# A change to a kernel

A Trainium2 kernel in Tile. Each change is traced through the code before it is run; then its result is given, and at the end why.

## The inputs

From the reference program:

~~~python
D_MODEL = 1024
BATCH = 1
SEQ = 256
DEPTH = 2
N_BRANCH = 4
HEAD_DIM = 64
BRANCH_WIDTH = D_MODEL // N_BRANCH
N_HEADS = BRANCH_WIDTH // HEAD_DIM
NORM_EPS = 1e-6
RW_DECAY_LORA = 64
RW_AAA_LORA = 64
RW_GATE_LORA = 128
RW_DECAY_SCALE = 0.606531
RW_LN_EPS = 64e-5
SB_BLOCK = 128
RET_CHUNK = 128
RET_GN_EPS = 1e-5
ROPE_BASE = 10000.0
CONV_WIDTH = 31
CONV_LN_EPS = 1e-5
D_FF = 2816
N_EXPERTS = 8
TOP_K = 2
D_FF_EXPERT = 1408
MOE_BLOCK = 256
RW_IN = 3 * BRANCH_WIDTH + RW_DECAY_LORA + RW_AAA_LORA + RW_GATE_LORA
SB_IN = 3 * BRANCH_WIDTH
RET_IN = 4 * BRANCH_WIDTH
CONV_IN = 2 * BRANCH_WIDTH
N_IN = RW_IN + SB_IN + RET_IN + CONV_IN
MIX_SPLITS = [RW_IN, RW_IN + SB_IN, RW_IN + SB_IN + RET_IN]
RW_SPLITS = [BRANCH_WIDTH, 2 * BRANCH_WIDTH, 3 * BRANCH_WIDTH,
             3 * BRANCH_WIDTH + RW_DECAY_LORA, 3 * BRANCH_WIDTH + RW_DECAY_LORA + RW_AAA_LORA]
DEPTH_2 = 1
N_HEADS_2 = 8
N_KV_GROUPS = 2
GROUP_SIZE = N_HEADS_2 // N_KV_GROUPS
CMP_STRIDE = 16
def setup_inputs(seed=0):
    out = dict(first_inputs(seed))
    for name, value in second_inputs(seed + 1).items():
        if name != "x":
            out[name + "_2"] = value
    return out
def setup_inputs(seed=0):
    import zlib
    import numpy as np
    out = dict(_drawn_inputs(seed))
    spreads = {}
    factors = {'rw_w2': 3.013,
     'rw_k_k': 15.136,
     'rw_ln_b': 8.0,
     'sb_q_norm': 3.072,
     'sb_k_norm': 2.737,
     'conv_b': 7.087,
     'conv_ln_b': 8.0,
     'q_norm_gain_2': 8.0,
     'k_norm_gain_2': 8.0,
     'cmp_b1_2': 8.0,
     'lru_ba_2': 64.0,
     'lru_bx_2': 45.236,
     'rel_bias_2': 5.845}
    for name, (base, spread) in spreads.items():
        noise = np.random.default_rng([zlib.crc32(name.encode()), seed]).standard_normal(out[name].shape)
        drawn = base * np.exp(spread * noise) if base else spread * noise
        out[name] = __import__('jax').numpy.asarray(drawn.astype(out[name].dtype))
    for name, factor in factors.items():
        out[name] = (out[name] * factor).astype(out[name].dtype)
    return out
~~~

## The kernel

This version passes the check below. Parts that the changes do not touch are left out, as marked.

~~~python
import math
from contextlib import ExitStack
import numpy as np
import concourse.bass as bass
import concourse.tile as tile
from concourse import mybir
F32 = mybir.dt.float32
F32R = mybir.dt.float32r
I32 = mybir.dt.int32
AF = mybir.ActivationFunctionType
OP = mybir.AluOpType
AX = mybir.AxisListType
PSUM = bass.MemoryType.PSUM
DRAM = bass.MemoryType.DRAM
P = 128
T = 256
LL = (0, 512)
PLACES = {
    "mix0": (("decay", 192), ("keys", 238), ("ret s", 623), ("ret v", 632), ("ret t", 740), ("solve", 753), ("turn", 764), ("state 2", 800),
             ("state 3", 810), ("conv n", 861), ("stick q", 915), ("stick s", 936), ("out", 955), ("stick c", 1002)),
    "mix1": (("decay", 192), ("keys", 246), ("ret s", 623), ("ret v", 632), ("ret t", 740), ("solve", 753), ("turn", 764), ("state 2", 800),
             ("state 3", 810), ("conv n", 861), ("stick q", 915), ("stick s", 936), ("out", 955), ("stick c", 1002)),
    "ffn": (("sums", 66), ("factor", 104)),
# ... lines 24 to 29 stand in the diff
_C = {}
def _constants():
    s = np.arange(P)[:, None]
    t = np.arange(P)[None, :]
    f = np.float32
    same = (s // 64) == (t // 64)
    lt = (s < t).astype(f)
# ... lines 37 to 59 left out
    mix["gs"] = (np.exp(-pos * lg) * 0.125).reshape(P, 8)
# ... lines 61 to 83 left out
    line = np.zeros((33, 384), f)
# ... lines 85 to 92 left out
def build(tc, I, out, dbg=None, upto=99):
    nc = tc.nc
    V, S, G = nc.vector, nc.scalar, nc.gpsimd
    dma = nc.sync.dma_start
    es = ExitStack()
    nosync = mybir.DependencyInfo(mybir.DependencyClass.NoSync, mybir.DependencyReason.DATA)
    def dump(name, ap):
        if dbg is not None and name in dbg:
            nc.gpsimd.dma_start(out=dbg[name], in_=ap)
    cp = es.enter_context(tc.tile_pool(name="cp", bufs=1))
    wp = es.enter_context(tc.tile_pool(name="wp", bufs=4))
    pp = es.enter_context(tc.tile_pool(name="pp", bufs=4, space=PSUM))
    dp = es.enter_context(tc.tile_pool(name="dp", bufs=1, space=DRAM))
    marks, prods, named = {}, [], [None]
    class Recorded:
        def __getattr__(self, name):
            def call(*a, **k):
                i = getattr(nc.tensor, name)(*a, **k)
                if named[0]:
                    marks[named[0]], named[0] = i, None
# ... lines 113 to 115 left out
    def mark(k):
        named[0] = k
    def placed(stage):
        for k, f in PLACES.get(stage, ()):
            tc.add_manual_dep(marks[k].ins, prods[f].ins.name, nosync, reason="filled")
        marks.clear()
        prods.clear()
# ... lines 123 to 125 left out
    def mm(b, ap, lhsT, rhs, start=True, stop=True, chain=False):
        i = TE.matmul(ap, lhsT, rhs, start=start, stop=stop, skip_group_check=True)
        if chain:
            k = id(b)
            if k in last_in and last_in[k][0] is b:
                tc.add_manual_dep(i.ins, last_in[k][1].ins.name, nosync, reason="bank order")
            last_in[k] = (b, i)
        return i
    ap_ = es.enter_context(tc.tile_pool(name="acts", bufs=1))
    ctile = {}
    late = {}
# ... lines 137 to 150 left out
    def loaded_rows(pool, items, name, eng, hold=lambda i: i):
        n = sum(r for _, _, r in items)
        rows = pool.tile([P, P], F32, name=name + "r", tag=name + "r", bufs=1)
        if n < P:
            hold(V.memset(rows, 0.0))
        o, where = 0, {}
        for key, src, r in items:
            where[key] = (o, r)
            if src.shape[-1] == 64:
                for hf in range(2):
                    eng.dma_start(out=rows[o:o + r, hf * 64:hf * 64 + 64], in_=src)
# ... lines 162 to 165 left out
    def turned_columns(loaded, hold=lambda i: i):
        rows, n, where, name = loaded
        ps = bank("mm")
        hold(TE.transpose(ps[:, :P], rows, ident))
        cols = cp.tile([P, 2, n], F32, name=name)
        hold(V.tensor_copy(out=cols[:, 0], in_=ps[:, :n]))
        V.tensor_scalar(cols[:, 1], ps[:, :n], 0.5, None, op0=OP.mult)
        def get(k, l=0, of=1, half=0):
            a, r = where[k]
            r //= of
            return cols[:, half, a + l * r:a + (l + 1) * r]
        return get
    def split(src, hi, lo):
        S.copy(out=hi, in_=src)
        V.tensor_sub(out=lo, in0=src, in1=hi)
    def wsplit(raw, k, n, perm=False):
        with tc.high_priority(offset=HP[0]):
            return wsplit_(raw, k, n, perm)
    HP = [0, 0]
    more = {"pool": None, "raw": 0, "split": 0, "few": 0, "lead": 0}
    turn = {"raw": 0, "split": 0}
    lead = {"n": 0, "ops": (), "hold": (), "late": None}
    behind = []
    def slot(kind, shapes):
# ... lines 190 to 193 left out
        at = min(more["lead"], own)
# ... lines 195 to 198 left out
    def spare(pool, raw, split_, lead=0):
        more.update(pool=pool, raw=raw, split=split_, few=0, lead=lead)
        turn.update(raw=0, split=0)
    def wsplit_(raw, k, n, perm):
# ... lines 203 to 205 left out
        if perm:
            for g in range(2):
# ... lines 208 to 210 left out
                for kk in range(k):
                    a = S.copy(out=hv[:, kk], in_=src[:, kk])
                    i = V.tensor_sub(out=ov[:, kk], in0=src[:, kk], in1=hv[:, kk])
            late["perm"] = a, i
        else:
            a = S.copy(out=h, in_=raw)
            i = V.tensor_sub(out=o, in0=raw, in1=h)
            if lead["n"]:
                lead["n"] -= 1
                if lead["late"] and not lead["n"]:
                    tc.add_manual_dep(i.ins, lead["late"].ins.name, nosync, reason="choice first")
                for x, y in zip((a, i), lead["ops"]):
                    tc.add_manual_dep(x.ins, y.ins.name, nosync, reason="activations first")
                for r in lead["hold"]:
                    tc.add_manual_dep(r.ins, i.ins.name, nosync, reason="first half first")
                lead["hold"] = ()
            if behind:
                for x, y in zip((a, i), behind.pop(0) or ()):
                    tc.add_manual_dep(x.ins, y.ins.name, nosync, reason="norm first")
        return h, o
    def wload(src, k, n, rows=False, pinned=False, halves=False):
        with tc.high_priority(offset=HP[1]):
            return wload_(src, k, n, rows, pinned, halves)
    def wload_(src, k, n, rows, pinned, halves):
        raw, = slot("raw", [("raw", [P, 2048], F32)])
# ... lines 236 to 245 left out
        elif halves:
            for x in range(2):
                ks = slice(x * k // 2, (x + 1) * k // 2)
                dma(out=r[:, ks], in_=src.rearrange("(k p) n -> p k n", p=P)[:, ks])
# ... lines 250 to 254 left out
    def wstream(W, c0, cn, K, perm=False, rows=False, raw=None, pre=None):
        if raw is not None:
            h, o = wsplit(raw, K, cn, perm)
            yield 0, K, h, o
            return
        per = 2048 // cn if cn in (256, 512, 1024) else 4
        for k0 in range(0, K, per):
            kn = min(per, K - k0)
            rs = slice(k0 * P, (k0 + kn) * P)
            src = [W[rs, a:a + w] for a, w in c0] if isinstance(c0, list) else W[rs, c0:c0 + cn]
            raw = pre.pop(0) if pre else wload(src, kn, cn, rows)
            st = max(1, 1024 // cn) if cn in (256, 512, 1024) else 2
            for k1 in range(0, kn, st):
                ks = min(st, kn - k1)
                h, o = wsplit(raw[:, k1:k1 + ks], ks, cn, perm)
                yield k0 + k1, ks, h, o
    def dense(W, c0, cn, K, act, jobs, perm=False, rows=False, raw=None, pre=None):
        kth = lambda a, kc: a[kc // 2][:, kc % 2] if isinstance(a, list) else a[:, kc]
# ... lines 273 to 293 left out
        for k0, ks, h, o in wstream(W, c0, cn, K, perm, rows, raw, pre):
            for kk in range(ks):
                kc = k0 + kk
                ah, al = kth(act[0], kc), kth(act[1], kc)
                for b, isfirst, kind, off, n, ap, j in regions:
# ... lines 299 to 303 left out
                    for q, (a, m) in enumerate(ps):
# ... lines 305 to 307 left out
                        if st:
                            if isfirst:
                                first[id(b)] = i
                            else:
                                tc.add_manual_dep(i.ins, first[id(b)].ins.name, nosync, reason="bank order")
# ... lines 313 to 332 left out
        V.tensor_copy(out=rb, in_=r.unsqueeze(2).to_broadcast([P, 2, P]))
# ... lines 334 to 352 left out
        V.tensor_copy(out=rb[:w, :nt].rearrange("p a h d -> p (a h) d"), in_=r[:w].unsqueeze(2).to_broadcast([w, 2 * nt, 64]))
# ... lines 354 to 376 left out
    def norm(gain, pool, tag, bufs, room=(), ahead=400, halves=False):
        early = [], []
        sums = None
        for q in range(4):
# ... lines 381 to 385 left out
            if tag == "gth" and q < 3:
                tc.add_manual_dep(late["residuals"][q + 1].ins, i.ins.name, nosync, reason="pair by pair")
# ... lines 388 to 397 left out
            if halves and q == 1:
                for r in late["residuals"][2:]:
                    tc.add_manual_dep(r.ins, i2.ins.name, nosync, reason="first half first")
# ... lines 401 to 403 left out
        with tc.high_priority(offset=ahead):
# ... lines 405 to 407 left out
        def finish():
            for q in range(4):
                hf = room[q] if room else pool.tile([P, 2, T], F32, name="nhf", tag=tag, bufs=bufs)
# ... lines 411 to 414 left out
        late.update(early=early, rsb=rsb[:, None, :].to_broadcast([P, 2, T]), finish=finish)
# ... lines 416 to 418 left out
        V.tensor_reduce(out=st[:, 0], in_=y, axis=AX.X, op=OP.add)
        V.tensor_scalar(st[:, 0], st[:, 0], -1.0 / 64, None, op0=OP.mult)
        V.tensor_tensor(out=y, in0=y, in1=st[:, 0].unsqueeze(2).to_broadcast([P, 8, 64]), op=OP.add)
        sq = mp.tile([P, 8, 64], F32, name=nm + "sq", tag="lnsq")
        S.activation(out=sq, in_=y, func=AF.Square)
        V.tensor_reduce(out=st[:, 1], in_=sq, axis=AX.X, op=OP.add)
        r = inv_sqrt(mp, st[:, 1], 8, 1.0 / 64, eps_v, nm + "is")
        V.tensor_tensor(out=y, in0=y, in1=r.unsqueeze(2).to_broadcast([P, 8, 64]), op=OP.mult)
# ... lines 427 to 443 left out
    def mix_layer(l):
        with ExitStack() as ls_:
            mg = ls_.enter_context(tc.tile_pool(name=f"mg{l}", bufs=1, reuse_waits="tile"))
            mp = ls_.enter_context(tc.tile_pool(name=f"mix{l}", bufs=1, reuse_waits="tile"))
            W = I["w_in"][l]
# ... lines 449 to 513 left out
            kk = t2("kk")
# ... lines 515 to 552 left out
            def solve(j):
# ... lines 554 to 613 left out
                for ci, c in enumerate(chunks):
                    b_ = bank()
                    for o0 in (0, 256):
                        for h in range(4):
                            b, r0 = h // 2, (h % 2) * 64
                            x_ = br[c, j, h * 64:(h + 1) * 64] if o0 == 0 else aq[c, h]
                            mm(b_, b_[r0:r0 + 64, o0 + b * 64:o0 + (b + 1) * 64], mu_[c, h, 0:64], x_, chain=True)
                    for b in range(2):
                        for lhs, rhs, s0 in ((br, mu_, True), (kr, vr, False)):
                            for par in range(2):
                                h, r0 = 2 * b + par, par * 64
                                hs = slice(h * 64, (h + 1) * 64)
                                x_ = mu_[c, h, 64:128] if s0 else vr[c, j, hs]
# ... lines 627 to 746 left out
            def stick():
                gq = mp.tile([P, 1], F32, name="gq")
                V.tensor_scalar(gq, pc("sq"), 0.125, None, op0=OP.mult)
                sqs = [tmp([P, 2, T], "ssq", tg) for tg in ("kk", "bt")]
# ... lines 751 to 759 left out
                mark("stick s")
                for h in range(4):
# ... lines 762 to 769 left out
                    e = S.activation(out=tm, in_=tm, func=AF.Exp, scale=-1.0)
# ... lines 771 to 773 left out
                with tc.high_priority(offset=1000):
                    for tm in sps:
                        lns.append(S.activation(out=tm, in_=tm, func=AF.Ln, bias=1.0))
                        tc.add_manual_dep(lns[-1].ins, e.ins.name, nosync, reason="one table")
                obs = []
                mark("stick c")
                for hp in range(2):
                    for h in (2 * hp, 2 * hp + 1):
# ... lines 782 to 789 left out
                        tc.add_manual_dep(e.ins, lns[-1].ins.name, nosync, reason="one table")
# ... lines 791 to 806 left out
            def retention():
# ... lines 808 to 817 left out
                V.tensor_tensor(out=vv, in0=vv, in1=C("gs").unsqueeze(2).to_broadcast([P, 8, 64]), op=OP.mult)
                o = big().rearrange("p (a b) -> p a b", b=64)
                for hp in range(2):
                    scs = []
                    for par in range(2):
                        r0, b_, h = par * 64, bank(), 2 * hp + par
                        sc = big()[:, :384]
                        if hp == par == 0:
                            mark("ret s")
# ... lines 827 to 833 left out
                    if hp == 0:
                        mark("ret v")
                    for par in range(2):
                        h, sc = 2 * hp + par, scs[par]
                        hs = slice(h * 64, (h + 1) * 64)
                        mm(b_, b_[:, par * 64:(par + 1) * 64], sc[:, 0:P], rvr[:, 0, hs], chain=True)
                        o_ = b_[:, P + par * 64:P + (par + 1) * 64]
                        mm(b_, o_, sc[:, P:T], rvr[:, 0, hs], stop=False, chain=True)
                        mm(b_, o_, sc[:, T:384], rvr[:, 1, hs], start=False, chain=True)
# ... lines 843 to 851 left out
                mark("ret t")
# ... lines 853 to 885 left out
            gens.update(A=solve(0), B=solve(1), T=tail(), C=conv(), K=stick(), R=retention())
# ... lines 887 to 892 left out
            tc.add_manual_dep(late["yw"].ins, late["sk"].ins.name, nosync, reason="scores first")
            def gates(i):
                ths = []
                for g in range(2):
                    _, gb = dense(I["w_gate"][l, i], g * 512, 512, KC, hact, TJ)
                    for c in range(2):
                        th = mg.tile([P, 512], F32, name="gth", tag="gth", bufs=13)
                        S.activation(out=th, in_=gb[2 * c], func=AF.Tanh, scale=0.5)
# ... lines 901 to 928 left out
            for g in range(2):
# ... lines 930 to 932 left out
                for c in range(2):
                    q = 2 * g + c
                    th = mg.tile([P, 512], F32, name="gth", tag="gth", bufs=13)
                    S.activation(out=th, in_=gb[2 * c], func=AF.Tanh, scale=0.5)
# ... lines 937 to 961 left out
    def late_constants(pool, loaded):
# ... lines 963 to 966 left out
        S.activation(out=l1[:, 0], in_=pc2("lam"), func=AF.Abs)
        S.activation(out=l1[:, 0], in_=l1[:, 0], func=AF.Exp, scale=-1.0)
        V.tensor_scalar(l1[:, 1], l1[:, 0], 2.0, None, op0=OP.add)
        V.reciprocal(out=l1[:, 1], in_=l1[:, 1])
        V.tensor_tensor(out=l1[:, 0], in0=l1[:, 0], in1=l1[:, 1], op=OP.mult)
        V.tensor_tensor(out=l1[:, 1], in0=l1[:, 0], in1=l1[:, 0], op=OP.mult)
# ... lines 973 to 976 left out
        V.tensor_tensor(out=l1[:, 2], in0=l1[:, 2], in1=l1[:, 0], op=OP.mult)
# ... lines 978 to 981 left out
        late.update(pc2=pc2, spl=spl, lines=lines)
# ... lines 983 to 985 left out
        S.copy(out=lsb, in_=ps[:8, :384])
# ... lines 987 to 994 left out
                cw1[s_].append(raw)
        late["cw1"] = cw1
    def nsa_qkv(np_, W, hact):
        fl = lambda a: a.rearrange("p a b -> p (a b)")
        q = np_.tile([P, 4, T], F32, name="nq")
        k2 = np_.tile([P, 2, T], F32, name="nk2")
        vs = np_.tile([P, 2, 2, P], F32, name="nvs")
# ... lines 1002 to 1007 stand in the diff
            S.activation(out=vs[:, j, 0], in_=a3[j], func=AF.Copy, scale=late["rcol"][:, j:j + 1])
        load_cw1(np_)
        (a0, a1), _ = dense(W, [(1024, 256), (1792, 24)], 280, KC, late["early"], [("T", 0, 128), ("R", 128, 152)])
        late["finish"]()
        V.tensor_tensor(out=k2[:, 1], in0=a0, in1=late["rsb"][:, 0], op=OP.mult)
        brg = np_.tile([P, 2, 24], F32, name="brg")
        hc = np_.tile([P, 2], F32, name="hc")
        V.tensor_scalar(hc, late["rcol"], 0.5, None, op0=OP.mult)
        for j in range(2):
            S.activation(out=vs[:, j, 1], in_=a1[j][:, :128], func=AF.Copy, scale=late["rcol"][:, j:j + 1])
            S.activation(out=brg[:, j], in_=a1[j][:, 128:], func=AF.Tanh, scale=hc[:, j:j + 1])
        V.tensor_scalar(brg, brg, 0.25, 0.25, op0=OP.mult, op1=OP.add)
# ... lines 1020 to 1024 left out
    def silu_gate(np_, W, c0, hact, name, perm):
# ... lines 1026 to 1028 left out
        for c in range(2):
            th = np_.tile([P, 512], F32, name="nth", tag="nth", bufs=2)
            S.activation(out=th, in_=bk[2 * c], func=AF.Tanh, scale=0.5)
            V.scalar_tensor_tensor(fl(gn[:, 2 * c:2 * c + 2]), th, 1.0, bk[2 * c], op0=OP.add, op1=OP.mult)
        return gn
    def head_norm(np_, src, n, gains, mul):
        sq = np_.tile([P, 512], F32, name="hnsq", tag="hnsq", bufs=2)
        S.activation(out=sq[:, :n], in_=src, func=AF.Square)
        rn = head_scale(np_, sq, n, 1.0 / 64, 1e-6, "hs", "kc scale")
        for c, g_ in gains:
            V.scalar_tensor_tensor(src[:, c], src[:, c], g_, rn[:, c], op0=OP.mult, op1=OP.mult)
    def nsa(np_, q, k2, vs, ck, brg, bias, ncw2):
# ... lines 1041 to 1050 left out
        rns = head_scales(np_, sqs, 1.0 / 64, 1e-6, "hn", rbs, "scale")
        for c in range(2):
            V.scalar_tensor_tensor(srcs[c], srcs[c], gq, rns[c], op0=OP.mult, op1=OP.mult)
        for c in range(2):
            cs = slice(c * T, (c + 1) * T)
# ... lines 1056 to 1058 left out
        kc = np_.tile([P, 15], F32, name="nkc")
        for s_ in range(2):
            kk = np_.tile([P, 2, T], F32, name="nkk", tag="nkk", bufs=2)
            for g in range(2):
                src = ck[g * 64:(g + 1) * 64, s_]
                for x, y in ((S.copy(out=kk[64:128, g, 0:T - 1], in_=src[:, 1:T]), 0), (V.tensor_copy(out=kk[0:64, g], in_=src), 1)):
                    tc.add_manual_dep(x.ins, late["q splits"][y].ins.name, nosync, reason="splits first")
            bl = np_.tile([P, 16, 2, 16], F32, name="nbl", tag="nbl", bufs=2)
            G.memset(bl[:, :, :, 15:16], 0.0)
            k0 = kk[:, :, :]
            pst = k0.ap[0][0]
            pe = late["pc2"]("pe")[:, 16 * s_:16 * s_ + 16]
            for g in range(2):
                vw = bass.AP(tensor=k0.tensor, offset=k0.offset + g * T, ap=[[pst, P], [2, 16], [16, 15]])
# ... lines 1073 to 1090 left out
            w2 = ncw2[:, s_]
            b_ = bank()
            if s_ == 0:
                for g in range(2):
                    for hb in range(2):
                        mm(b_, b_[g * 64:(g + 1) * 64, 0:15], w2[:, hb], hid[:, hb, g * 16:g * 16 + 15], start=hb == 0, stop=hb == 1, chain=True)
                S.copy(out=kc, in_=b_[:, 0:15])
                head_norm(np_, kc, 15, [(slice(0, 15), late["pc2"]("kn")[:, 0:1])], None)
            else:
# ... lines 1100 to 1105 left out
                mark("cmp v")
                for hb in range(2):
                    mm(b_, b_[:, 0:64], hp_[:, hb], w2[:, hb], start=hb == 0, stop=hb == 1)
# ... lines 1109 to 1115 left out
        for j in range(2):
            js = slice(j * P, (j + 1) * P)
# ... lines 1118 to 1120 left out
            for g in range(2):
                b_ = bank()
                r0 = g * 64
                for b in range(4):
                    mm(b_, b_[:, b * 16:b * 16 + 15], q[r0:r0 + 64, b, js], kc[r0:r0 + 64])
# ... lines 1126 to 1131 left out
            V.tensor_tensor(out=cv, in0=cv, in1=bcn(st[:, 0], n), op=OP.subtract)
# ... lines 1133 to 1143 left out
            if j == 0:
                mark("cmp t")
# ... lines 1146 to 1153 left out
            for s_ in range(2):
# ... lines 1155 to 1167 left out
                for g in range(2):
# ... lines 1169 to 1178 left out
                    for kt in range(nk):
                        b_ = bank()
                        if kt == 0 and s_ == 0 and (g == 0 or j == 1):
                            mark(f"att {j}" + "b" * g)
# ... lines 1183 to 1188 left out
            for b in range(4):
                cols = slice(b * P, (b + 1) * P)
# ... lines 1191 to 1200 left out
    def lru(np_, W, hact):
# ... lines 1202 to 1217 left out
        for x, (dst, bn) in enumerate(((ra, "ba"), (ri, "bx"))):
            for c in range(2):
                b_ = bank()
                for z in range(2):
                    b = 2 * c + z
                    mm(b_, b_[:, z * T:(z + 1) * T], bd[:, x, b], uc[:, b])
                    S.activation(out=dst[:, b], in_=b_[:, z * T:(z + 1) * T], func=AF.Tanh, scale=0.5, bias=late["pc2"](bn, half=1)[:, b:b + 1])
# ... lines 1225 to 1229 left out
        V.scalar_tensor_tensor(ri, ri, 1.0, uc, op0=OP.add, op1=OP.mult)
        pad(np_, 64, "padl")
        a2 = np_.tile([P, 4, T], F32, name="la2", tag="lu")
        S.activation(out=a2, in_=ra, func=AF.Exp, scale=2.0)
        tn = np_.tile([P, 4, T], F32, name="ltn", tag="lbd")
        S.activation(out=tn, in_=ra, func=AF.Tanh, scale=-1.0)
        S.activation(out=ra, in_=ra, func=AF.Exp)
        V.scalar_tensor_tensor(tn, a2, 1.0, tn, op0=OP.add, op1=OP.mult)
        S.activation(out=tn, in_=tn, func=AF.Sqrt, scale=0.0625)
        V.tensor_tensor(out=ri, in0=ri, in1=tn, op=OP.mult)
        G.memset(ra[:, :, 0:1], 0.0)
        V.tensor_tensor_scan(fl(uc), fl(ra), fl(ri), 0.0, OP.mult, OP.add)
        yield
        return uc
    def second():
        W = I["w_in_2"]
        with ExitStack() as ss_:
            gp = ss_.enter_context(tc.tile_pool(name="sg2", bufs=1, reuse_waits="tile"))
# ... lines 1248 to 1254 stand in the diff
            ncw2 = np_.tile([P, 2, 2, 64], F32, name="ncw2")
            nc.gpsimd.dma_start(out=ncw2, in_=I["cmp_w2_2"].rearrange("s (a p) d -> p s a d", p=P))
            bd = np_.tile([P, 2, 4, P], F32, name="lbd")
            G.memset(bd, 0.0)
            for x, nm in enumerate(("lru_wa_2", "lru_wx_2")):
                for hf in range(2):
                    nc.gpsimd.dma_start(out=bd[hf * 64:(hf + 1) * 64, x, :, hf * 64:(hf + 1) * 64], in_=I[nm].rearrange("(b z) d e -> z d b e", z=2)[hf])
# ... lines 1262 to 1279 left out
            yb = box["b"]
            V.tensor_tensor(out=yb, in0=yb, in1=gl, op=OP.mult)
            ybh = np_.tile([P, 4, T], F32R, name="ybh", tag="lra")
            ybl = np_.tile([P, 4, T], F32R, name="ybl", tag="lri")
            split(yb, ybh, ybl)
# ... lines 1285 to 1290 left out
            for key, goff in (("b", 3864), ("a", 2840)):
                gate[key] = []
                for g in range(2):
                    _, gb = dense(W, goff + g * 512, 512, KC, hact, TJ)
                    for c in range(2):
                        th = gp.tile([P, 512], F32, name="g2h", tag="g2h", bufs=9)
                        S.activation(out=th, in_=gb[2 * c], func=AF.Tanh, scale=0.5)
# ... lines 1298 to 1301 left out
            for key, wname, act in (("b", "w_proj_b_2", (ybh, ybl)), ("a", "w_proj_a_2", (yah, yal))):
                for g in range(2):
                    _, bb = dense(I[wname], g * 512, 512, 4, act, TJ, rows=(key == "a"))
                    for c in range(2):
                        x_ = 2 * g + c
                        th = gate[key][x_]
                        V.scalar_tensor_tensor(th, th, 1.0, bb[2 * c], op0=OP.add, op1=OP.mult)
                        if key == "a":
                            m_ = gate["b"][x_]
                            V.tensor_tensor(out=m_, in0=m_, in1=th, op=OP.add)
                            split(m_.rearrange("p (a b) -> p a b", b=T), mh[:, 2 * x_:2 * x_ + 2], ml[:, 2 * x_:2 * x_ + 2])
            xr = np_.tile([P, 2, D], F32, name="xr", tag="nbias")
            for j in range(2):
                for hf in range(2):
                    b_ = bank()
                    for c in range(4):
                        TE.transpose(b_[:, c * P:(c + 1) * P], xT[:, hf * 4 + c, j * P:(j + 1) * P], ident)
                    S.copy(out=xr[:, j, hf * 512:(hf + 1) * 512], in_=b_)
# ... lines 1320 to 1326 left out
    def moe(gain):
        with ExitStack() as fs:
            fp = fs.enter_context(tc.tile_pool(name="moe", bufs=1, reuse_waits="tile"))
            own = 6, 2
            spare(fp, *own, 3)
            FE = 1408
            w13 = I["moe_w1"][0], I["moe_w3"][0]
            pre = [], []
            for n in range(own[0] + 2):
                c0, x, k = n // 4 * 512, n // 2 % 2, n % 2 * 4
                pre[x].append(wload(w13[x][0, k * P:(k + 4) * P, c0:c0 + 512], 4, 512, pinned=True))
            pad(fp, 448, "padx")
            xg = fp.tile([P, 2, KC, 2, P], F32R, name="xg")
            hT = fp.tile([P, KC, T], F32, name="hT", tag="y", bufs=2)
            cload("c_moe", fp, nc.gpsimd)
            rt = fp.tile([P, KC, 32], F32, name="rt")
            G.memset(rt, 0.0)
            nc.gpsimd.dma_start(out=rt[:, :, 0:8], in_=I["router"][0].rearrange("(k p) e -> p k e", p=P))
            msq = [fp.tile([P, 2, T], F32, name="msq", tag="mth", bufs=3) for _ in range(3)]
            pad(fp, 256, "padu")
            mu = fp.tile([P, 2, 11, P], F32R, name="mu")
            pad(fp, 192, "pads")
            hr = [ap_.tile([P, 2, D], F32R, name=f"hr{x}", tag=t_, bufs=1) for x, t_ in enumerate(("acth", "actl"))]
            lg = bank("mm")
            rows = [[bank() for _ in range(2)] for _ in range(2)]
            for q in range(4):
                for c in range(2):
                    k = 2 * q + c
                    S.activation(out=hT[:, k], in_=xT[:, k], func=AF.Copy, scale=gain[:, k:k + 1])
                sq = msq.pop() if msq else fp.tile([P, 2, T], F32, name="msq", tag="mth", bufs=3)
                i = V.tensor_tensor(out=sq, in0=xT[:, 2 * q:2 * q + 2], in1=xT[:, 2 * q:2 * q + 2], op=OP.mult)
                if q == 1:
                    for r in late["residuals"][2:]:
                        tc.add_manual_dep(r.ins, i.ins.name, nosync, reason="first half first")
# ... lines 1361 to 1369 left out
            with tc.high_priority(offset=400):
                part = fp.tile([P, T], F32, name="part")
# ... lines 1372 to 1376 left out
                L0, L1 = lv[:, :, 0:8], fp.tile([P, 2, 8], F32, name="L1")
                bc8 = lambda a: a.unsqueeze(2).to_broadcast([P, 2, 8])
                hot = fp.tile([P, 2, 2, 8], F32, name="hot")
                mx = fp.tile([P, 2, 2], F32, name="mx")
                t1 = fp.tile([P, 2, 8], F32, name="t1")
                ix = fp.tile([P, 2], F32, name="ix")
                for q, L in enumerate((L0, L1)):
# ... lines 1384 to 1388 left out
                    if q == 0:
                        V.scalar_tensor_tensor(L1, hot[:, q], -3e38, L0, op0=OP.mult, op1=OP.add)
                        rs = inv_sqrt(fp, lv[:, :, 8], 2, 1.0 / D, 1e-6, "mrs")
                msk = fp.tile([P, 2, 8], F32, name="msk")
# ... lines 1393 to 1398 left out
                pos = fp.tile([P, 2, 8], F32, name="pos")
                V.scalar_tensor_tensor(pos, b_[:, 0:16].rearrange("p (a b) -> p a b", b=8), 1.0, msk, op0=OP.add, op1=OP.mult)
                V.tensor_scalar(pos, pos, 1.0, None, op0=OP.subtract)
                cnt = fp.tile([P, 2, 8], F32, name="cnt")
# ... lines 1403 to 1405 left out
                cnti = fp.tile([P, 1], I32, name="cnti")
                V.tensor_copy(out=cnti, in_=cnt[:, 1, 0:1])
                for j in range(2):
                    for hf in range(2):
                        hs = slice(hf * 512, (hf + 1) * 512)
                        S.activation(out=hr[0][:, j, hs], in_=rows[j][hf], func=AF.Copy, scale=rs[:, j:j + 1])
                        i = V.scalar_tensor_tensor(hr[1][:, j, hs], rows[j][hf], rs[:, j:j + 1], hr[0][:, j, hs], op0=OP.mult, op1=OP.subtract)
                        tc.add_manual_dep(i.ins, picked.ins.name, nosync, reason="choice first")
            g12 = fp.tile([P, 2, 2], F32, name="g12")
            gate = fp.tile([P, 2, 8], F32, name="gate")
# ... lines 1416 to 1426 left out
            def gather(e0, off, box, both=False):
                Q = fp.tile([P, 2, 2, P], F32R, name="Q", tag="Q")
                at = pos[:, :, e0:e0 + 2]
                if off:
                    pe_ = fp.tile([P, 2, 2], F32, name="pe_", tag="pe_", bufs=2)
# ... lines 1432 to 1435 left out
                for q, x in sorted(pieces, key=lambda p: p[1]) if both else pieces:
                    b_ = bank()
                    for c in range(2):
                        kc = q * 2 + c
                        for j in range(2):
                            mm(b_, b_[:, c * T:(c + 1) * T], hr[x][:, j, kc * P:(kc + 1) * P], Q[:, j].rearrange("p a b -> p (a b)"), start=j == 0, stop=j == 1, chain=True)
# ... lines 1442 to 1452 left out
                pt_ = fp.tile([P, 2, T], F32R, name="pt_", tag="pt_", bufs=2)
                S.copy(out=pt_.rearrange("p a b -> p (a b)"), in_=b_)
                yield
                b_ = bank()
                for e in range(2):
                    for j in range(2):
                        mm(b_, b_[:, e:e + 1], Qf[:, j, e], gate[:, j, e0 + e:e0 + e + 1], start=j == 0, stop=j == 1, chain=True)
                gs = fp.tile([P, 2], F32, name="gs", tag="gs", bufs=2)
# ... lines 1461 to 1467 stand in the diff
                turned = []
                def turn_(c0, cn, th):
                    b_ = bank()
                    nb = cn // P
                    for c in range(nb):
                        TE.transpose(b_[:, c * P:(c + 1) * P], th[:, c * P:(c + 1) * P], ident)
                    f0 = c0 // P
                    split(b_[:, :cn].rearrange("p (a b) -> p a b", b=P), uh[:, f0:f0 + nb], ul[:, f0:f0 + nb])
                for c0 in range(0, FE, 512):
                    cn = min(512, FE - c0)
                    ((a_,),), _ = dense(w13[0][e], c0, cn, KC, xge, [("S", 0, cn)], pre=pre[0])
                    th = fp.tile([P, 512], F32, name="mth", tag="mth", bufs=3)
                    S.activation(out=th[:, :cn], in_=a_, func=AF.Tanh, scale=0.5)
                    V.scalar_tensor_tensor(th[:, :cn], th[:, :cn], 1.0, a_, op0=OP.add, op1=OP.mult)
                    if c0 == 0 and between:
                        between()
                    if turned:
                        turn_(*turned.pop())
                    ((c_,),), _ = dense(w13[1][e], c0, cn, KC, xge, [("S", 0, cn)], pre=pre[1])
# ... lines 1487 to 1492 stand in the diff
                    for kk in range(ks):
                        kc = k0 + kk
                        for hf in range(2):
                            cs = slice(hf * 512, (hf + 1) * 512)
                            for q, (x_, m_) in enumerate(((uh[:, kc], h[:, kk, cs]), (uh[:, kc], o[:, kk, cs]), (ul[:, kc], h[:, kk, cs]))):
                                mm(None, yb[hf], x_, m_, start=kc == 0 and q == 0, stop=kc == 10 and q == 2)
                        if steps:
                            next(steps, None)
                y = fp.tile([P, 2, D], F32R, name="y", tag="y", bufs=2)
                for hf in range(2):
                    hs = slice(hf * 512, (hf + 1) * 512)
# ... lines 1504 to 1514 stand in the diff
                        for n, (y_, pt_) in enumerate(ps):
                            mm(b_, b_[:, c * T:(c + 1) * T], y_, pt_, start=n == 0, stop=n == len(ps) - 1, chain=True)
                    xv = xT[:, 2 * q:2 * q + 2].rearrange("p a b -> p (a b)")
                    late["adds"] = (late.get("adds", []) + [V.tensor_tensor(out=xv, in0=b_, in1=xv, op=OP.add)])[-4:]
            full = nc.values_load(cnti[0:1, 0:1], min_val=0, max_val=T)
            held = dict(more), dict(turn)
            more["few"] = 1
            with tc.If(full > P):
                gates()
                for e in range(8):
# ... lines 1525 to 1527 left out
                    y = ffn(e, box[1][:, e % 2:e % 2 + 1])
                    scatter([(y, box[0][:, e % 2])])
            more.update(held[0])
            turn.update(held[1])
            now, nxt, pending = [], [], []
            gates()
            run(gather(0, 0, now, True))
            lead.update(n=2, ops=(), hold=(), late=late["Q"])
            for e in range(8):
                i = e % 2
                ready, steps = [], None
                if i == 0 or e == 7:
                    ready, pending = pending, []
# ... lines 1541 to 1552 stand in the diff
    ones = cp.tile([P, P], F32, name="ones")
    V.memset(ones, 1.0)
    smallc = cp.tile([P, 8], F32, name="smallc")
    V.memset(smallc, -0.5)
    mhalf = smallc[:, 0:1]
    xT = cp.tile([P, KC, T], F32, name="xT")
    start = {}
# ... lines 1560 to 1566 left out
    def first_norm(mg, mp):
        half = lambda: [[mg.tile([P, 512], F32, name="gth", tag="gth", bufs=13) for _ in range(2)] for _ in range(2)]
        x_rows, h_rows = half(), half()
# ... lines 1570 to 1574 left out
        start["pre"] = {1: [wload(I["w_in"][0, k * P:(k + 4) * P, 512:1024], 4, 512, halves=True) for k in (0, 4)],
# ... lines 1576 to 1580 left out
        V.tensor_tensor(out=xs[:, 0], in0=xs[:, 0], in1=xs[:, 1], op=OP.add)
        rs = inv_sqrt(mp, xs[:, 0], 2, 1.0 / D, 1e-6, "xis")
# ... lines 1583 to 1591 left out
        for q in range(4):
            ps = rows_turned(h_rows, q)
            for c in range(2):
                k = 2 * q + c
                gk, pv = gains("nm", 0, 2)[:, k:k + 1], ps[:, c * T:(c + 1) * T]
                x = S.activation(out=hh[:, k], in_=pv, func=AF.Copy, scale=gk)
                y = V.scalar_tensor_tensor(hl[:, k], pv, gk, hh[:, k], op0=OP.mult, op1=OP.subtract)
# ... lines 1599 to 1612 left out
    for l in range(2):
# ... lines 1614 to 1618 left out
        if l == 0:
            with ExitStack() as fs:
                fp = fs.enter_context(tc.tile_pool(name="ffn", bufs=2, reuse_waits="tile"))
                spare(fp, 4, 2)
                placed(None)
                hact = norm(gains("nf", l, 2), fp, "fth", 18, halves=True)
# ... lines 1625 to 1627 left out
                def down(f0, uh, ul):
                    for k0, ks, h, o in wstream(I["ffn_w2"][0][f0 * P:(f0 + 2) * P], 0, 1024, 2):
                        for kk in range(ks):
                            kc = f0 + k0 + kk
                            a0, a1 = uh[:, k0 + kk], ul[:, k0 + kk]
                            for b in range(KC):
                                acc = accs[b // 2][:, (b % 2) * T:(b % 2 + 1) * T]
                                cs = slice(b * P, (b + 1) * P)
                                for q, (x_, m_) in enumerate(((h[:, kk, cs], a0), (h[:, kk, cs], a1), (o[:, kk, cs], a0))):
                                    st = kc == 0 and q == 0
                                    i = TE.matmul(acc, x_, m_, start=st and b % 2 == 0, stop=kc == F // P - 1 and q == 2, skip_group_check=True)
                                    if st and b % 2 == 0:
                                        first[b // 2] = i
                                    elif st:
                                        tc.add_manual_dep(i.ins, first[b // 2].ins.name, nosync, reason="bank order")
                def down_last(rs):
                    parts = [(f0 + k0 + kk, h[:, kk], o[:, kk], uh[:, k0 + kk], ul[:, k0 + kk]) for f0, uh, ul in rs
                             for k0, ks, h, o in wstream(I["ffn_w2"][0][f0 * P:(f0 + 2) * P], 0, 1024, 2) for kk in range(ks)]
                    for b in range(KC):
                        acc = accs[b // 2][:, (b % 2) * T:(b % 2 + 1) * T]
                        cs = slice(b * P, (b + 1) * P)
                        for kc, h, o, a0, a1 in parts:
                            for q, (x_, m_) in enumerate(((h[:, cs], a0), (h[:, cs], a1), (o[:, cs], a0))):
                                i = TE.matmul(acc, x_, m_, start=False, stop=kc == F // P - 1 and q == 2, skip_group_check=True)
                                if last[0] is not None:
                                    tc.add_manual_dep(i.ins, last[0].ins.name, nosync, reason="one pair after the other")
                                last[0] = None
                        if b % 2:
                            last[0] = i
                            residual(accs[b // 2], b - 1)
                last = [None]
                ready = []
                for g0 in range(0, F, 512):
# ... lines 1661 to 1666 left out
                    for c in range(cn // T):
                        th = fp.tile([P, 512], F32, name="fth", tag="fth", bufs=18)
                        a_ = ba[2 * c]
                        if g0 == 0:
                            a_ = fp.tile([P, 512], F32, name="fsc", tag="fth", bufs=18)
                            V.tensor_tensor(out=a_.rearrange("p (a b) -> p a b", b=T), in0=ba[2 * c].rearrange("p (a b) -> p a b", b=T), in1=late["rsb"], op=OP.mult)
                        S.activation(out=th, in_=a_, func=AF.Tanh, scale=0.5)
                        V.scalar_tensor_tensor(th, th, 1.0, a_, op0=OP.add, op1=OP.mult)
                        tts.append(th)
                    done, ready = ready, []
# ... lines 1677 to 1680 left out
                    for c in range(cn // T):
# ... lines 1682 to 1685 left out
                        uh = fp.tile([P, 2, T], F32R, name="uh", tag="uh", bufs=4)
                        ul = fp.tile([P, 2, T], F32R, name="ul", tag="ul", bufs=4)
                        split(th.rearrange("p (a b) -> p a b", b=T), uh, ul)
                        ready.append((g0 // P + 2 * c, uh, ul))
# ... lines 1690 to 1692 left out
                    if g0 == LL[0]:
                        lc = late_constants(fp, late_loads(fp))
                    if g0 >= LL[1]:
                        next(lc, None)
                placed("ffn")
                run(lc)
                turn["split"] = 3
                down_last(ready)
# ... lines 1701 to 1734 left out
~~~

## The check

Each version is built for the chip and then run in the instruction-level simulator with its race detector on. The run must end, and the outputs must be finite and agree with the reference within bounds. A version can fail by a data race, a semaphore race, a deadlock, NaN or inf, wrong values, a read of memory that it has not written, or a refusal by the build. The simulator fills memory that was never written with NaN and refuses most reads of bytes that still belong to an earlier tile. Tile gives a tile its slot at its first write; tiles of one tag take their slots in the order in which the code first writes them, while other ready work may be reordered; a deadlock over slots is found when the kernel is built.

## Change 1, to the kernel above

~~~diff
--- before.py
+++ after.py
@@ -24,6 +24,7 @@
     "second": (("sums", 70), ("factor", 105), ("scale", 484), ("kc scale", 565), ("cmp v", 576), ("cmp t", 625), ("att 0", 672), ("att 1", 860),
                ("att 1b", 914)),
 }
+SCATTER = 11
 D = 1024
 KC = 8
 NEG = -1e30
@@ -1002,6 +1003,8 @@
         ck = np_.tile([P, 2, T], F32, name="nck")
         tj = [("T", 128 * c, 128) for c in range(4)]
         (a0, a1, a2, a3), bk = dense(W, 512, 512, KC, late["early"], [("T", 0, 128), ("T", 128, 128), ("T", 256, 128), ("R", 384, 128)])
+        if "scatter" in late:
+            print("SCAT", late["scatter"].ins.name, [p.ins.name for p in prods[:3]], [r.ins.name for r in late["adds"]])
         V.tensor_tensor(out=ck, in0=bk[0].rearrange("p (a b) -> p a b", b=T), in1=late["rsb"], op=OP.mult)
         V.tensor_tensor(out=k2[:, 0], in0=a2, in1=late["rsb"][:, 0], op=OP.mult)
         for j in range(2):
@@ -1248,7 +1251,7 @@
             np_ = ss_.enter_context(tc.tile_pool(name="nsa", bufs=1, reuse_waits="tile"))
             room = [np_.tile([P, 4, T], F32, name="room", tag=t_) for t_ in ("lra", "lri")]
             placed(None)
-            lead.update(n=1, ops=(), hold=late["adds"][1:] if "adds" in late else (), late=None)
+            lead.update(n=1, ops=(), hold=late["adds"][2:] if "adds" in late else (), late=None)
             hact = norm(gains("ng"), gp, "g2h", 9, [r[:, 2 * c:2 * c + 2] for r in room for c in range(2)], 0)
             fl = lambda a: a.rearrange("p a b -> p (a b)")
             cload("c_nsa", np_, nc.gpsimd)
@@ -1461,7 +1464,7 @@
                 V.tensor_copy(out=gs, in_=b_[:, 0:2])
                 box[:] = pt_, gs
                 yield
-            def ffn(e, gs, pre=(None, None), between=None, steps=None):
+            def ffn(e, gs, pre=(None, None), between=None, steps=None, last=None):
                 w2 = I["moe_w2"][0, e]
                 xge = xg[:, 0, :, e % 2], xg[:, 1, :, e % 2]
                 uh, ul = mu[:, 0], mu[:, 1]
@@ -1487,6 +1490,22 @@
                     V.tensor_tensor(out=th[:, :cn], in0=th[:, :cn], in1=c_, op=OP.mult)
                     turned.append((c0, cn, th))
                 yb = [bank(), bank()]
+                if last:
+                    y = fp.tile([P, 2, D], F32R, name="y", tag="y", bufs=2)
+                    for hf in range(2):
+                        for k0, ks, h, o in wstream(w2, hf * 512, 512, 11):
+                            if hf == 0 and k0 == 2:
+                                turn_(*turned.pop())
+                            for kk in range(ks):
+                                kc = k0 + kk
+                                for q, (x_, m_) in enumerate(((uh[:, kc], h[:, kk]), (uh[:, kc], o[:, kk]), (ul[:, kc], h[:, kk]))):
+                                    mm(None, yb[hf], x_, m_, start=kc == 0 and q == 0, stop=kc == 10 and q == 2)
+                        hs = slice(hf * 512, (hf + 1) * 512)
+                        S.activation(out=y[:, 0, hs], in_=yb[hf], func=AF.Copy, scale=gs)
+                        late["y lo"] = V.scalar_tensor_tensor(y[:, 1, hs], yb[hf], gs, y[:, 0, hs], op0=OP.mult, op1=OP.subtract)
+                        if hf == 0:
+                            last(y, (0, 1))
+                    return y
                 for k0, ks, h, o in wstream(w2, 0, 1024, 11):
                     if k0 == 2:
                         turn_(*turned.pop())
@@ -1504,11 +1523,13 @@
                     S.activation(out=y[:, 0, hs], in_=yb[hf], func=AF.Copy, scale=gs)
                     V.scalar_tensor_tensor(y[:, 1, hs], yb[hf], gs, y[:, 0, hs], op0=OP.mult, op1=OP.subtract)
                 return y
-            def scatter(parts):
+            def scatter(parts, qs=range(4)):
                 if not parts:
                     return
-                for q in range(4):
+                for q in qs:
                     b_ = bank()
+                    if q == 2:
+                        mark("scatter")
                     for c in range(2):
                         cs = slice((2 * q + c) * P, (2 * q + c + 1) * P)
                         ps = [(y[:, x, cs], pt_) for y, pt_ in parts for x in range(2)]
@@ -1541,12 +1562,14 @@
                 if i and e < 7:
                     nxt = []
                     steps = gather(e + 1, 0, nxt)
-                y = ffn(e, now[1][:, i:i + 1], pre, lambda a=ready: scatter(a), steps)
+                half = (lambda y, qs, r=now[0][:, i]: scatter([(y, r)], qs)) if e == 7 else None
+                y = ffn(e, now[1][:, i:i + 1], pre, lambda a=ready: scatter(a), steps, half)
                 pending.append((y, now[0][:, i]))
                 if steps:
                     run(steps)
                     now = nxt
-            scatter(pending)
+            scatter(pending, (2, 3))
+            late["scatter"] = marks.pop("scatter")
             spare(None, 0, 0)
     cload("c_id", cp, nc.sync)
     ident, bones = C("ident"), C("bones")
~~~

### Trace

1. The diff, hunk by hunk.
- `SCATTER = 11`: a module constant that no printed line reads.
- `nsa_qkv`: a build-time `print` of `late["scatter"]`, `prods[:3]` and `late["adds"]`.
- `second`: `hold` becomes `late["adds"][2:]` instead of `[1:]`.
- `ffn`: new argument `last` and a new down-projection branch, which touches PSUM `yb[0]`, `yb[1]`, tile `y` (tag "y", bufs=2), the raw and split weight slots, and `turn_`.
- `scatter`: argument `qs`, and `mark("scatter")` at q == 2.
- Expert loop: the lambda `half` for e == 7, the final `scatter(pending, (2, 3))`, and `marks.pop("scatter")`.

2. The print: could it raise? `late["scatter"]` is what `marks.pop` returned, the recorded value `i` of `marks[named[0]], named[0] = i, None`; `placed` already uses `marks[k].ins`. `prods[f].ins.name` is used there as well, and a slice of a list never raises. Entries of `late["adds"]` already have `.ins` read through `hold`. The print adds no instruction.

3. The weight stream with cn = 512. `per = 2048 // 512 = 4`, so k0 is 0, 4, 8 with kn 4, 4, 3. `st = 1024 // 512 = 2`, so the yields are (0,2), (2,2), (4,2), (6,2), (8,2), (10,1). All eleven row blocks appear once. A raw load fills 4·512 = 2048 columns of `[P, 2048]`, the last one 1536. A split holds 1024 columns, as it did for one row block of 1024. The source columns `hf * 512` to `hf * 512 + 512` lie in the 1024 columns of `moe_w2`. The two passes make 6 raw loads, where the old stream (per = 2) also made 6, and 12 splits instead of 11. The body of `slot` is left out; `spare(None, 0, 0)` resets `turn` afterwards, so the odd split does not carry over.

4. Is `uh` complete when read? The dense loop appends c0 = 0, 512, 1024 to `turned` and pops the earlier two, one per later trip. One entry (1024, 384) remains. At hf = 0 the yield with `k0 == 2` exists, so `turn_` writes `uh[:, 8:11]` and `ul[:, 8:11]`. The matmuls before that read kc 0 and 1; those after it go up to kc 10. In pass hf = 1 the `hf == 0` test prevents a pop from an empty list. No block is read unwritten.

5. Accumulation. `mm(None, yb[hf], ...)` starts at kc 0, q 0 and stops at kc 10, q 2, with 33 matmuls per half. Each writes the whole bank of 512 fp32, so the repeated writes of the same bytes are ordered dependences. The three products match the old ones, with `h[:, kk]` replacing `h[:, kk, cs]`: same `[P, 512]` columns of weight. The Trainium skill limits one matmul output to a 2 KiB bank, and 512 fp32 fits exactly.

6. Evacuation operands. The activation reads `yb[hf]` in PSUM and writes `y[:, 0, hs]` in SBUF. The vector op has a single PSUM tensor input `yb[hf]`, the scalar `gs` and the SBUF tensor `y[:, 0, hs]`. These are the shapes of the old tail, and no two PSUM tensor inputs arise. `late["y lo"]` merely stores a handle.

7. The early scatter: does it read unfinished halves of `y`? `last(y, (0, 1))` runs after the hf = 0 writes. For q 0 and 1, c 0 and 1, `cs` covers columns 0 to 511, precisely half 0. The final `scatter(pending, (2, 3))` covers 512 to 1023, written in pass hf = 1 before `ffn` returns. Each q is added once for expert 7, so no double addition. The lambda's `r=now[0][:, i]` is bound with i = 1 and equals what `pending.append` stores. For e = 7 `i and e < 7` is false, so `steps` is None and omitting `next(steps)` loses nothing.

8. Slots of tag "y". At e = 6 `ready` takes y4 and y5 and `between` scatters them. At e = 7 `ready` takes y6, also scattered in `between`. Expert 7's `y` is first written after that in code, with y5's slot released; the two-slot rotation is unchanged.

9. Bank order. `yb = [bank(), bank()]` only names tiles; first writes now run yb[0], turn bank, scatter q0, scatter q1, yb[1]. Could q0 or q1 hold a bank that yb[1] needs? Their release requires only their adds into `xT`. The adds for q0 and q1 are positions 0 and 1 of the last four: `[-4:]` after appending q0, q1, then q2, q3. `adds[2:]` therefore excludes both.

10. The hold edge and a cycle. In `wsplit_`, `add_manual_dep(r.ins, i.ins.name, ...)` makes q2 and q3 adds wait for the first weight split of `second`. That split needs a raw load and split slots, possibly freed by expert 7's hf = 1 matmuls. Those matmuls need yb[1], `uh` and weights, none of which waits for the q2 or q3 add. With `[1:]` the q1 add, now ahead of pass hf = 1, would have been held past it; the narrowed slice removes that edge. The two scatter banks held are fewer than the three held before. Lines 401 to 403 of `norm`, which could set `lead["ops"]`, are left out; the change removes an edge there and adds none. The cycle does not form.

11. The marks. Each `mark("scatter")` is followed by a `TE.matmul` in `mm` within the same q, so the name is consumed at once. Earlier scatters, those inside `tc.If` included, only overwrite the entry. The last scatter has non-empty `pending` and reaches q = 2, so the `pop` finds its key, before `placed(None)` clears `marks`. `prods` for "second" is counted after that clear, so the placement indices do not shift.

12. Early adds into `xT` for q 0 and 1 while expert 7 continues: `hT`, the squares and `xg` come from `xT` or `hr` earlier in the code, and pass hf = 1 reads `uh`, `ul` and weights only. Readers in `second` follow through tracked dependences.

13. Weighing: no fault was found. The riskiest new access is the q0/q1 scatter ahead of yb[1], where a held add could have closed a slot cycle; `hold=late["adds"][2:]` closes it. Remaining risk lies in the unseen `slot` and `bank` bodies. The forecast is a pass.

Verdict before the run: it passes the check (chance of passing: 84 in 100).

### Result

The version passed the check.

## Why change 1 passed

A near version deadlocked:

~~~text
DeadlockException: Deadlock detected!
Tile wh_17096 (needed by I-17098, InstTensorCopy from kernel.py::217) is waiting for a slot of tag 'wh' (without tag= or offset=, a tile's tag is its name) of pool 'wp' (bufs=3); all of that tag's slots are held by wh_16992, wh_17026, wh_17062.
Tile raw_17265 (needed by I-17266, InstDMACopy from kernel.py::252) is waiting for a slot of tag 'raw' (without tag= or offset=, a tile's tag is its name) of pool 'wp' (bufs=3); all of that tag's slots are held by raw_17060, raw_17144, raw_17191.
If the tiles on a line above must be live at the same time, raise bufs= for their tag or give some of them another tag.
[cut]
~~~

From that version to this one:

~~~diff
--- before.py
+++ after.py
@@ -1005,5 +1005,5 @@
         (a0, a1, a2, a3), bk = dense(W, 512, 512, KC, late["early"], [("T", 0, 128), ("T", 128, 128), ("T", 256, 128), ("R", 384, 128)])
         if "scatter" in late:
-            tc.add_manual_dep(late["scatter"].ins, prods[SCATTER].ins.name, nosync, reason="filled")
+            print("SCAT", late["scatter"].ins.name, [p.ins.name for p in prods[:3]], [r.ins.name for r in late["adds"]])
         V.tensor_tensor(out=ck, in0=bk[0].rearrange("p (a b) -> p a b", b=T), in1=late["rsb"], op=OP.mult)
         V.tensor_tensor(out=k2[:, 0], in0=a2, in1=late["rsb"][:, 0], op=OP.mult)
~~~

The pass holds because the matmuls of the last half of the final scatter are tied to no product that is written after them in code; only the adds of q 2 and 3 still wait, for the first weight split of `second`, and that hold closes no cycle. `late["scatter"]` is only a handle: `marks.pop("scatter")` takes the first matmul of that scatter's q == 2, and `print("SCAT", ...)` reads names and orders nothing.

The near version had `tc.add_manual_dep(late["scatter"].ins, prods[SCATTER].ins.name, nosync, reason="filled")` there. It made that scatter matmul wait for `prods[11]`, counted after `placed(None)` and so belonging to the second layer. This is the only line that differs, so every cycle the build found must use that edge. The message shows the effect: `wh_17096` cannot get a slot while three `wh` tiles stay held, and `raw_17265` stands behind three `raw` tiles.

The rule in the message is that a tile waits until a holder of its tag is released. Which path closed the loop is not pinned: the message is cut, and the bodies of `bank` and `slot` are left out. The passing version drops the edge. The narrowed add hold `late["adds"][2:]`, which leaves the q1 add, now in front of `yb[1]`, unheld, stands in both versions, so it does not explain the difference between them.

On a chip. No chip run of this version is shown, and a pass in the simulator leaves that open.

The trace in hindsight. The forecast was right. Step 2 decided it with "The print adds no instruction", together with step 11, which showed that the mark is taken and popped safely. Step 10 closed the hold edges: the last four adds are q0 to q3, so `[2:]` holds two where `[1:]` held three.

Recounted: 6 raw loads before and after, 11 splits before and 12 now, 33 matmuls per half, and a last turned block of 384 columns. 

Steps 3, 9 and 10 leaned on the unseen `slot` and `bank`; the pass settles that, at build, the extra split and the interleaved banks fit. Whether `[1:]` would have deadlocked is not run.

To carry over. When a matmul is tied by a manual dependence to a product that the code issues later, check whether that product needs weight or bank slots that are released only after the tied matmul runs.
